# A change to a kernel

A Trainium2 kernel in raw Bass for eight cores. Each change is traced through the code before it is run; then its result is given, and at the end why.

## The inputs

From the reference program:

~~~python
D_MODEL = 1024
BATCH = 8
SEQ = 2048
DEPTH = 1
DEC_BATCH = 128
DEC_SEQ = 4
PAST_LEN = 16384
PAGE_SIZE = 128
D_MIX = D_MODEL
D_POOL = D_MIX // 2
D_CONV = D_MIX - D_POOL
POOL_WINDOWS = (2, 4, 8, 16)
N_POOL_GROUPS = len(POOL_WINDOWS)
POOL_GC = D_POOL // N_POOL_GROUPS
POOL_BUF = max(POOL_WINDOWS) - 1
N_CONV_HEADS = 8
CONV_HEAD_DIM = D_CONV // N_CONV_HEADS
CONV_W = 3
D_FF = 2816
D_IN_PROJ = D_POOL + 3 * D_CONV
RMS_EPS = 1e-6
kernel_name = 'hybrid_pool_shortconv_convffn_step'
def setup_inputs(seed: int = 0) -> dict:
    key = jax.random.key(seed)
    ks = jax.random.split(key, 24)
    f32 = jnp.float32
    nrm = lambda k, s, sc: jax.random.normal(k, s, f32) * sc
    return {
        'x_prompt': nrm(ks[0], (BATCH, SEQ, D_MODEL), 1.0),
        'x_sample': nrm(ks[1], (DEC_BATCH, DEC_SEQ, D_MODEL), 1.0),
        'state_pool': nrm(ks[2], (DEPTH, DEC_BATCH, POOL_BUF, D_POOL), 1.0),
        'state_conv': nrm(ks[3], (DEPTH, DEC_BATCH, CONV_W - 1, D_CONV), 1.0),
        'state_ffn': nrm(ks[4], (DEPTH, DEC_BATCH, CONV_W - 1, 2 * D_FF), 1.0),
        'c_prompt': nrm(ks[5], (BATCH, D_MODEL), 1.0),
        'c_sample': nrm(ks[6], (DEC_BATCH, D_MODEL), 1.0),
        'w_ada': nrm(ks[7], (DEPTH, D_MODEL, 6 * D_MODEL), 0.02),
        'b_ada': nrm(ks[8], (DEPTH, 6 * D_MODEL), 0.02),
        'g_pre_mix': 1.0 + nrm(ks[9], (DEPTH, D_MODEL), 0.05),
        'g_post_mix': 1.0 + nrm(ks[10], (DEPTH, D_MODEL), 0.05),
        'g_pre_ffn': 1.0 + nrm(ks[11], (DEPTH, D_MODEL), 0.05),
        'g_post_ffn': 1.0 + nrm(ks[12], (DEPTH, D_MODEL), 0.05),
        'w_in': nrm(ks[13], (DEPTH, D_MODEL, D_IN_PROJ), D_MODEL ** -0.5),
        'pool_w': nrm(ks[14], (DEPTH, N_POOL_GROUPS, POOL_GC, POOL_GC), POOL_GC ** -0.5),
        'pool_scale': 1.0 + nrm(ks[15], (DEPTH, D_POOL), 0.1),
        'conv_w': nrm(ks[16], (DEPTH, CONV_W, D_CONV), CONV_W ** -0.5),
        'w_out': nrm(ks[17], (DEPTH, D_MIX, D_MODEL), D_MIX ** -0.5),
        'ffn_w_up': nrm(ks[18], (DEPTH, D_MODEL, 2 * D_FF), D_MODEL ** -0.5),
        'ffn_conv_w': nrm(ks[19], (DEPTH, CONV_W, 2 * D_FF), CONV_W ** -0.5),
        'ffn_w_down': nrm(ks[20], (DEPTH, D_FF, D_MODEL), D_FF ** -0.5),
    }
~~~

## The kernel

This version passes the check below. Parts that the changes do not touch are left out, as marked.

~~~python
import numpy as np
from contextlib import ExitStack
import concourse.bass as bass
import concourse.mybir as mybir
from concourse.bass_utils import run_bass_kernel_spmd
F32 = mybir.dt.float32
BF16 = mybir.dt.bfloat16
AF = mybir.ActivationFunctionType
ALU = mybir.AluOpType
NCORES = 8
D = 1024
KC = 8
T = 2048
NS = 16
DS = 4
TS = NS * DS
# ... lines 17 to 21 left out
WIN = (2, 4, 8, 16)
PB = 15
NV = 196
V_GPRE = 0
V_GFFN = 8
V_BADA = 16
V_PSC = 48
# ... lines 29 to 34 left out
class Region:
# ... lines 36 to 40 left out
    def alias(self, olds):
        for o in olds:
            if o.w is not None:
                self.r.append(o.w)
            self.r.extend(o.r)
# ... lines 46 to 50 left out
class Op:
    __slots__ = ("eng", "fn", "deps", "order", "sig", "need", "dma", "sem", "n", "idx", "cost", "nbytes", "start", "fin")
# ... lines 53 to 59 left out
        self.eng = eng
# ... lines 61 to 67 left out
    def activation(self, out=None, in_=None, func=None, bias=None, scale=None, accum_out=None):
        self.us += 0.2 + 0.0008 * _free(in_) + (0.2 if accum_out is not None else 0.0) + (0.1 if scale is not None else 0.0)
# ... lines 70 to 79 left out
    def tensor_scalar(self, out, a, s1, s2, op0, op1=None):
        self._vec(out, 0.17, 0.0006)
# ... lines 82 to 93 left out
class Sched:
# ... lines 95 to 102 left out
        o.eng = eng
# ... lines 104 to 136 left out
    def op(self, eng, fn, reads=(), writes=(), deps=()):
        return self._mk(eng, fn, reads, writes, deps)
    def dma(self, eng, fn, sem, n, reads=(), writes=(), deps=()):
# ... lines 140 to 221 left out
    def emit(self, eng, e):
        waited = {}
        for o in self.ops[eng]:
# ... lines 225 to 229 left out
            for s, v in need.items():
                if waited.get(s, 0) < v:
# ... lines 232 to 247 left out
def mm_group(out_ap, lhs_list, rhs_list):
    def fn(e):
        n = len(lhs_list)
        inst = None
        for i in range(n):
            inst = e.matmul(out_ap, lhs_list[i], rhs_list[i], start=(i == 0), stop=(i == n - 1))
        return inst
    return fn
def mm_part(out_ap, lhs_list, rhs_list, first, last):
    def fn(e):
        n = len(lhs_list)
        inst = None
        for i in range(n):
            inst = e.matmul(out_ap, lhs_list[i], rhs_list[i], start=(first and i == 0), stop=(last and i == n - 1))
        return inst
    return fn
def tr_group(outs, ins, ident):
    def fn(e):
        inst = None
        for o, i in zip(outs, ins):
            inst = e.transpose(o, i, ident)
        return inst
    return fn
def build_program():
# ... lines 272 to 279 left out
    stp_d = din("st_pool", [128, 4 * NS * (PB + DS)])
# ... lines 281 to 286 left out
    pw_d = din("pool_w", [128, 512])
# ... lines 288 to 300 left out
    arena = es.enter_context(nc.sbuf_tensor("arena", [128, ARENA_BYTES // 2], BF16))
    cur = [0]
    place = {}
    def alloc(shape, dtype):
        esz = 4 if dtype == F32 else 2
        n = 1
        for s in shape[1:]:
            n *= s
        off = cur[0]
        cur[0] += (n * esz + 31) // 32 * 32
        assert cur[0] <= ARENA_BYTES, ("SBUF arena overflow", cur[0])
        ap = arena[:, off // 2: off // 2 + n * esz // 2]
        if dtype == F32:
            ap = ap.bitcast(F32)
        if len(shape) == 3:
            ap = ap.rearrange("p (a b) -> p a b", b=shape[2])
        elif len(shape) == 4:
            ap = ap.rearrange("p (a b c) -> p a b c", b=shape[2], c=shape[3])
        if shape[0] < 128:
            ap = ap[0:shape[0]]
        place[id(ap)] = (off, off + n * esz)
        return ap
    def overlap(lo, hi, olds):
        return [r for ap, regs in olds if place[id(ap)][0] < hi and lo < place[id(ap)][1] for r in regs]
    VECS = alloc([128, NV], F32)
    VD = alloc([128, 16], F32)
    CTS = alloc([128, KC, 18], F32)
    SC = alloc([128, KC, 18], BF16)
    G18 = alloc([18, D], F32)
    G1T = alloc([128, KC, 17], F32)
    S1T = alloc([128, KC, 17], F32)
# ... lines 332 to 335 left out
    INVC = alloc([128, 4, 16], F32)
# ... lines 337 to 350 left out
    TMP = alloc([128, D], F32)
    IDF = TMP[:, 0:128]
    h2a_off = cur[0]
    H2A = alloc([128, KC, 1024], BF16)
    end = cur[0]
    cur[0] = h2a_off
    ROWB1 = alloc([128, D], F32)
    ROWG1 = alloc([128, D], F32)
    assert cur[0] <= end
    cur[0] = end
    win_off = cur[0]
    WINP = alloc([128, KC, 512], BF16)
# ... lines 363 to 369 stand in the diff
    TT_ = [alloc([128, VW], F32) for _ in range(2)]
    SBW = NS * (PB + DS)
    TP = [alloc([128, SBW], F32) for _ in range(2)]
    QB = [alloc([128, 514], F32) for _ in range(4)]
    XC = alloc([128, 512], F32)
    ACC = alloc([128, 512], F32)
    VS = alloc([128, 4, NS, PB + DS], F32)
    QS = alloc([128, 4, NS, 2 + DS], F32)
    XCS = alloc([128, TS], F32)
    ACCS = alloc([128, TS], F32)
    XN1 = [alloc([128, D], BF16) for _ in range(4)]
    x_end = max(cur[0], x_off + 4 * 4096 + NPAIR * 2 * (1024 + TS))
# ... lines 382 to 386 left out
    PADA = [alloc([128, KC, 256], BF16) for _ in range(8)]
    assert cur[0] <= y_end
    cur[0] = y_end
    BYS = alloc([128, KC, TS], BF16)
    GT1P = alloc([128, D], F32)
    GT1S = alloc([128, D], F32)
    XN2 = [alloc([128, D], BF16) for _ in range(4)]
    p1_end = cur[0]
    XNS = QB[0].bitcast(BF16)[:, 0:D]
    G2COLS = 1024 + TS
# ... lines 397 to 401 left out
    TSB = [alloc([128, 4, TS], F32) for _ in range(2)]
# ... lines 403 to 421 left out
    PS = es.enter_context(nc.psum_tensor("ps", [128, 8, 512], F32))
    def psb(b):
        return PS[:, b, :].bitcast(BF16)
# ... lines 425 to 427 left out
    K = Sched()
    R = Region
    r_ps = [R("ps%d" % i) for i in range(8)]
# ... lines 431 to 436 left out
    r_tmp = R("tmp")
    r_vecs, r_vd, r_sc, r_idb, r_invc, r_eps = [R(n) for n in
                                                             ("vecs", "vd", "sc", "idb", "invc", "eps")]
    r_g1, r_s1, r_g2, r_s2 = R("g1"), R("s1"), R("g2"), R("s2")
    r_gt1, r_gt = R("gt1"), R("gt")
# ... lines 442 to 450 left out
    def release_xt(i):
        assert i not in xt_free
        xt_free.append(i)
# ... lines 454 to 477 left out
    def dma1(eng, out_ap, in_ap, reads=(), writes=(), sem=None, deps=()):
        return K.dma(eng, lambda e: [e.dma_start(out=out_ap, in_=in_ap)], sem if sem is not None else next_misc(), 1,
                     reads=reads, writes=writes, deps=deps)
    def flat(ap):
        return ap.rearrange("p k n -> p (k n)")
    def ring_load(src):
        i = ring_i[0] % RING_N
        ring_i[0] += 1
        dma1("pool", flat(RING[i]), src, writes=[r_ring[i]], sem=s_ring[i])
        return i
    def tile_rows(t):
        return (t * 128, 128) if t < 16 else (T, TS)
    ST_SS1, ST_RS1, ST_SSM, ST_RSM, ST_SS2, ST_RS2, ST_SSF, ST_RSF = range(8)
    r_stat = [[R("stat%d_%d" % (k, t)) for t in range(17)] for k in range(8)]
    def rms_act(src_ap, rows, k_ss, k_rs, t, src_regs, junk, r_junk):
        K.op("act", lambda e: e.activation(out=junk, in_=src_ap, func=AF.Square, accum_out=STAT[0:rows, k_ss, t:t + 1]),
             reads=src_regs, writes=[r_stat[k_ss][t], r_junk])
        K.op("act", lambda e: e.activation(out=STAT[0:rows, k_rs, t:t + 1], in_=STAT[0:rows, k_ss, t:t + 1],
                                           func=AF.Sqrt, bias=EPSB[0:rows, :], scale=1.0 / D),
# ... lines 497 to 500 left out
    def load_x(t, src_d, reads=(), deps=(), eng="sp"):
        r0, rows = tile_rows(t)
        xi = next_xt()
        dma1(eng, XT[xi][0:rows, :], src_d[r0:r0 + rows, :], reads=reads, writes=[r_xt[xi]], sem=s_xt[xi] if eng == "sp" else None, deps=deps)
        return xi
    dma1("sp", CTS, cT_d.rearrange("(kc p) s -> p kc s", p=128), writes=[r_sc])
    dma1("sp", IDF, ident_d, writes=[r_tmp])
    dma1("sp", VECS, vecs_d, writes=[r_vecs])
    r_poolw = R("poolw")
    r_win = [R("win%d" % i) for i in range(5)]
    r_wout = [R("wout%d" % i) for i in range(2)]
    r_xn1 = [R("xn1_%d" % i) for i in range(4)]
    r_xn2 = [R("xn2_%d" % i) for i in range(4)]
    r_xns = R("xns")
    xload = {}
    def h_load(t, eng="sp"):
        xload[t] = load_x(t, x_d, eng=eng)
    def h_buf(t):
        return (XN2[0], r_xn2[0]) if t == 16 else (XN1[t % 4], r_xn1[t % 4])
    def h_act(t):
        r0, rows = tile_rows(t)
        xi = xload[t]
        xn, r_xn = h_buf(t)
        rms_act(XT[xi][0:rows, :], rows, ST_SS1, ST_RS1, t, [r_xt[xi]], xn[0:rows, :], r_xn)
    def h_dve(t):
        r0, rows = tile_rows(t)
        xi = xload.pop(t)
        xn, r_xn = h_buf(t)
        rms_recip(rows, ST_RS1, t)
        if 8 <= t < 16:
            K.op("act", lambda e: e.activation(out=xn[0:rows, :], in_=XT[xi][0:rows, :], func=AF.Copy, scale=STAT[0:rows, ST_RS1, t:t + 1]),
                 reads=[r_xt[xi], r_stat[ST_RS1][t]], writes=[r_xn])
        else:
            K.op("dve", lambda e: e.tensor_scalar(xn[0:rows, :], XT[xi][0:rows, :], STAT[0:rows, ST_RS1, t:t + 1], None, ALU.mult),
                 reads=[r_xt[xi], r_stat[ST_RS1][t]], writes=[r_xn])
        release_xt(xi)
    for t in range(4):
        h_load(t)
    ada = {}
    r_pada = [R("pada%d" % i) for i in range(8)]
    def ada_src(vec, p):
        k = vec * 4 + p
        if vec < 2:
            return wada1_d[k * 128:(k + 1) * 128, :]
        return wada2_d[(k - 8) * 256:(k - 7) * 256, :].rearrange("(a q) n -> q a n", q=128)
    def ada_load(vec, p, deps=()):
        i = ada_i[0] % 2
# ... lines 548 to 564 stand in the diff
        for g, w in enumerate(WIN):
            for t in range(w - 1):
                inst = e.memset(INVC[:, g, t:t + 1], 1.0 / (t + 1))
            inst = e.memset(INVC[:, g, w - 1:16], 1.0 / w)
        return inst
    K.op("dve", _invc, writes=[r_invc])
    K.op("act", lambda e: e.activation(out=SC, in_=CTS, func=AF.Silu), reads=[r_sc], writes=[r_sc])
    K.op("dve", lambda e: e.tensor_copy(IDB, IDF), reads=[r_tmp], writes=[r_idb])
    def _vd(e):
        e.tensor_scalar(VD[:, 0:8], VECS[:, V_BADA + 8:V_BADA + 16], 1.0, None, ALU.add)
# ... lines 575 to 586 stand in the diff
    r_tp = [R("tp%d" % i) for i in range(2)]
    r_xc, r_acc, r_xcs, r_accs = R("xc"), R("acc"), R("xcs"), R("accs")
    r_vs = [R("vs%d" % i) for i in range(4)]
    r_qs = [R("qs%d" % i) for i in range(4)]
    r_rows1, r_rows2 = R("rows1"), R("rows2")
    r_hb = [[R("hb%d_%d" % (i, k)) for k in range(4)] for i in range(2)]
    r_hs = R("hs")
    r_by = [[R("by%d_%d" % (c, k)) for k in range(KC)] for c in range(4)]
    r_bys = [R("bys%d" % k) for k in range(KC)]
    def _z(e):
        inst = None
        for g in range(4):
            inst = e.memset(VB[g][:, 0:16], 0.0)
        for j in range(4):
            inst = e.memset(QB[j][:, 0:2], 0.0)
        for i in range(2):
            inst = e.memset(TP[i], 0.0)
        return inst
    K.op("pool", _z, writes=r_vb + r_qb + r_tp)
# ... lines 606 to 621 stand in the diff
        outs, ins = [], []
        for kk in range(2):
            for tt in range(4):
                outs.append(psb(bank)[:, kk * 512 + tt * 128:kk * 512 + (tt + 1) * 128])
                ins.append(xns[tt][:, (2 * gi + kk) * 128:(2 * gi + kk + 1) * 128])
        K.op("pe", tr_group(outs, ins, IDB), reads=r_xns_ + [r_idb], writes=[r_ps[bank]])
    def h_ev(gi, bank, eng, GT, ST, r_mod, dst, c0, r_dst):
        def f(e):
            inst = None
            for kk in range(2):
                kc = 2 * gi + kk
                o_, i_ = dst[:, kc, c0:c0 + 512], psb(bank)[:, kk * 512:(kk + 1) * 512]
                if eng == "act":
                    inst = e.activation(out=o_, in_=i_, func=AF.Identity, bias=ST[:, kc, 0:1], scale=GT[:, kc, 0:1])
                else:
                    inst = e.tensor_scalar(o_, i_, GT[:, kc, 0:1], ST[:, kc, 0:1], ALU.mult, ALU.add)
            return inst
        K.op(eng, f, reads=[r_ps[bank]] + r_mod, writes=[r_dst])
    def samp_tr_ev(bank, xn, r_xn, GT, ST, r_mod, dst, c0, r_dst):
        K.op("pe", tr_group([psb(bank)[:, kc * 128:kc * 128 + TS] for kc in range(KC)],
                            [xn[0:TS, kc * 128:(kc + 1) * 128] for kc in range(KC)], IDB[0:TS, 0:TS]),
             reads=[r_xn, r_idb], writes=[r_ps[bank]])
        src = psb(bank).rearrange("p (k n) -> p k n", k=KC)[:, :, 0:TS].rearrange("p k (s r) -> p k s r", r=DS)
        o_ = dst[:, :, c0:c0 + TS].rearrange("p k (s r) -> p k s r", r=DS)
        chain(K, "dve", [lambda e: e.tensor_tensor(o_, src, GT[:, :, 1:17].unsqueeze(3).to_broadcast([128, KC, NS, DS]), ALU.mult),
                         lambda e: e.tensor_tensor(o_, o_, ST[:, :, 1:17].unsqueeze(3).to_broadcast([128, KC, NS, DS]), ALU.add)],
              [r_ps[bank]] + r_mod, [r_dst])
    def h_T(c, gi, bank, eng):
        h_tr(gi, bank, XN1, r_xn1)
        h_ev(gi, bank, eng, G1T, S1T, [r_g1, r_s1], HB[c % 2], 0, r_hb[c % 2][gi])
    def ada_piece(vec, p, bank, dst, r_dst, bcol, gcol):
        wt, r_wt = ada.pop((vec, p))
        def f(e):
            inst = None
            for q in range(2):
                for kc in range(KC):
                    inst = e.matmul(PS[:, bank, q * 18:(q + 1) * 18], wt[:, kc, q * 128:(q + 1) * 128], SC[:, kc, :],
                                    start=(kc == 0), stop=(kc == KC - 1))
            return inst
        op = K.op("pe", f, reads=[r_wt, r_sc], writes=[r_ps[bank]])
        src = PS[:, bank, 0:36].rearrange("p (q s) -> p q s", q=2)[:, :, 0:17]
        d = dst[:, 2 * p:2 * p + 2, :]
        b = (VD if gcol is not None else VECS)[:, bcol + 2 * p:bcol + 2 * p + 2].unsqueeze(2).to_broadcast([128, 2, 17])
        fns = [lambda e: e.tensor_tensor(d, src, b, ALU.add)]
        if gcol is not None:
            g_ = VECS[:, gcol + 2 * p:gcol + 2 * p + 2].unsqueeze(2).to_broadcast([128, 2, 17])
            fns.append(lambda e: e.tensor_tensor(d, d, g_, ALU.mult))
        chain(K, "dve", fns, [r_ps[bank], r_vd, r_vecs], [r_dst])
        return op
    def gate_piece(vec, p, bank, rowb, rowg, r_rows, dstP, dstS, r_dst):
        wt, r_wt = ada.pop((vec, p))
        sl = slice(p * 256, (p + 1) * 256)
        K.op("pe", mm_group(PS[0:18, bank, 0:256], [SC[:, kc, :] for kc in range(KC)], [wt[:, kc, :] for kc in range(KC)]),
             reads=[r_wt, r_sc], writes=[r_ps[bank]])
        chain(K, "dve", [lambda e: e.tensor_tensor(G18[:, sl], PS[0:18, bank, 0:256], rowb[0:18, sl], ALU.add),
                         lambda e: e.tensor_tensor(G18[:, sl], G18[:, sl], rowg[0:18, sl], ALU.mult)],
              [r_ps[bank], r_rows], [r_g18])
        if p == 3:
            scr = dout("scr%d" % vec, [18, D])
            r_scr = R("scr%d" % vec)
            out_ops.append(dma1("sp", scr, G18, reads=[r_g18], writes=[r_scr]))
# ... lines 683 to 700 stand in the diff
    def mm_seq(jobs):
        def f(e):
            inst = None
            for (o_, l_, r_, st, sp_) in jobs:
# ... lines 705 to 712 stand in the diff
                 writes=[r_wout[hb]])
# ... lines 714 to 737 stand in the diff
        for lev in range(g + 1, 0, -1):
            sh = 1 << (lev - 1)
            bounds.append((sh, max(cur_lo, sh)))
            cur_lo = max(cur_lo - sh, 0)
        bounds.reverse()
        srcb, rsrc = V, rV
        for n_, (sh, lo_) in enumerate(bounds):
            dstb, rdst = TT_[n_ % 2], r_tt[n_ % 2]
            K.op("dve", lambda e, dstb=dstb, srcb=srcb, lo_=lo_, sh=sh: e.tensor_tensor(
                dstb[:, lo_:528], srcb[:, lo_:528], srcb[:, lo_ - sh:528 - sh], ALU.add), reads=[rsrc], writes=[rdst])
            srcb, rsrc = dstb, rdst
        Sw, rSw = srcb, rsrc
        Dt, rD = BY[c % 3][:, g, :], r_by[c][g]
        fns = [lambda e: e.scalar_tensor_tensor(Dt, Sw[:, 16:528], 1.0 / w, V[:, 16:528], ALU.mult, ALU.subtract)]
        if c == 0:
# ... lines 753 to 761 stand in the diff
            vf = VS[:, g, :, :].rearrange("p s r -> p (s r)")
            ps3 = PS[:, sbank, 0:TS]
            K.op("act", lambda e: e.activation(out=v3[:, :, PB:PB + DS], in_=ps3.rearrange("p (s r) -> p s r", r=DS),
                                               func=AF.Copy), reads=[r_ps[sbank]], writes=[r_vs[g]])
            srcb, rsrc = vf, r_vs[g]
            for n_ in range(g + 1):
                sh = 1 << n_
                lo_ = sh
                dstb, rdst = TP[n_ % 2], r_tp[n_ % 2]
                K.op("dve", lambda e, dstb=dstb, srcb=srcb, lo_=lo_, sh=sh: e.tensor_tensor(
                    dstb[:, lo_:SBW], srcb[:, lo_:SBW], srcb[:, lo_ - sh:SBW - sh], ALU.add), reads=[rsrc], writes=[rdst])
                srcb, rsrc = dstb, rdst
            s3 = srcb.rearrange("p (s r) -> p s r", r=PB + DS)
# ... lines 775 to 781 stand in the diff
        for hb in range(2):
            op = K.op("pe", mm_group(PS[:, b + hb, :], [POOLW[:, g, :]], [WOUT[:, g, hb * 512:(hb + 1) * 512]]),
                      reads=[r_poolw, r_wout[0]], writes=[r_ps[b + hb]])
        K.op("act", lambda e: e.activation(out=WOUT[:, g, :], in_=PS[:, b:b + 2, :].rearrange("p a n -> p (a n)"), func=AF.Copy),
             reads=[r_ps[b], r_ps[b + 1]], writes=[r_wfold[g]])
    def V_item(c, j, samp):
        bx, bc, bb = 2, 3, 4
        sbank = misc_bank() if samp else None
        for n_, bk in enumerate((bx, bc, bb)):
            K.op("pe", mm_seq(proj(c, bk, WINJ[j], 128 * n_, sbank, 64 * n_)),
                 reads=[r_win[1 + j]] + r_hb[c % 2] + ([r_hs] if samp else []),
                 writes=[r_ps[bk]] + ([r_ps[sbank]] if samp else []))
        w0 = VECS[:, V_CW + 0 * 4 + j:V_CW + 0 * 4 + j + 1]
        w1 = VECS[:, V_CW + 1 * 4 + j:V_CW + 1 * 4 + j + 1]
        w2 = VECS[:, V_CW + 2 * 4 + j:V_CW + 2 * 4 + j + 1]
        Q, rQ = QB[j], r_qb[j]
        K.op("act", lambda e: e.activation(out=XC, in_=PS[:, bx, :], func=AF.Copy), reads=[r_ps[bx]], writes=[r_xc])
        K.op("dve", lambda e: e.tensor_tensor(Q[:, 2:514], PS[:, bc, :], XC, ALU.mult), reads=[r_ps[bc], r_xc], writes=[rQ])
        K.op("act", lambda e: e.activation(out=ACC, in_=Q[:, 2:514], func=AF.Copy, scale=w2), reads=[rQ, r_vecs], writes=[r_acc])
        K.op("dve", lambda e: e.scalar_tensor_tensor(ACC, Q[:, 1:513], w1, ACC, ALU.mult, ALU.add), reads=[rQ, r_vecs], writes=[r_acc])
        K.op("dve", lambda e: e.scalar_tensor_tensor(ACC, Q[:, 0:512], w0, ACC, ALU.mult, ALU.add), reads=[rQ, r_vecs], writes=[r_acc])
        K.op("dve", lambda e: e.tensor_tensor(BY[c % 3][:, 4 + j, :], ACC, PS[:, bb, :], ALU.mult),
             reads=[r_acc, r_ps[bb]], writes=[r_by[c][4 + j]])
        if c < 3:
            K.op("act", lambda e: e.activation(out=Q[:, 0:2], in_=Q[:, 512:514], func=AF.Copy), reads=[], writes=[rQ])
        else:
            K.op("pool", lambda e: e.tensor_copy(NPC[:, j, PB:PB + 2], Q[:, 512:514]), reads=[rQ], writes=[r_npc[4 + j]])
        if samp:
            sb = PS[:, sbank, 0:3 * TS]
            q3 = QS[:, j, :, :]
            a3 = ACCS.rearrange("p (s r) -> p s r", r=DS)
            K.op("act", lambda e: e.activation(out=XCS, in_=sb[:, 0:TS], func=AF.Copy), reads=[r_ps[sbank]], writes=[r_xcs])
            K.op("dve", lambda e: e.tensor_tensor(q3[:, :, 2:6], sb[:, TS:2 * TS].rearrange("p (s r) -> p s r", r=DS),
                                                  XCS.rearrange("p (s r) -> p s r", r=DS), ALU.mult),
                 reads=[r_ps[sbank], r_xcs], writes=[r_qs[j]])
            K.op("act", lambda e: e.activation(out=a3, in_=q3[:, :, 2:2 + DS], func=AF.Copy, scale=w2),
                 reads=[r_qs[j], r_vecs], writes=[r_accs])
            chain(K, "dve", [
                lambda e: e.scalar_tensor_tensor(a3, q3[:, :, 1:1 + DS], w1, a3, ALU.mult, ALU.add),
                lambda e: e.scalar_tensor_tensor(a3, q3[:, :, 0:DS], w0, a3, ALU.mult, ALU.add)], [r_qs[j], r_vecs], [r_accs])
            K.op("dve", lambda e: e.tensor_tensor(BYS[:, 4 + j, :], ACCS, sb[:, 2 * TS:3 * TS], ALU.mult),
                 reads=[r_accs, r_ps[sbank]], writes=[r_bys[4 + j]])
# ... lines 824 to 827 left out
    def post_b1(t, b, xi, k_ss, k_rs, GTt, r_gtt, final):
        r0, rows = tile_rows(t)
        psv = PS[0:rows, b:b + 2, :].rearrange("p a n -> p (a n)")
        rms_act(psv, rows, k_ss, k_rs, t, [r_ps[b], r_ps[b + 1]], TMP[0:rows, :], r_tmp)
        rms_recip(rows, k_rs, t)
        K.op("dve", lambda e: e.scalar_tensor_tensor(TMP[0:rows, :], psv, STAT[0:rows, k_rs, t:t + 1], GTt[0:rows, :],
                                                     ALU.mult, ALU.mult),
             reads=[r_ps[b], r_ps[b + 1], r_stat[k_rs][t], r_gtt], writes=[r_tmp])
        K.op("dve",
             lambda e: e.tensor_tensor(XT[xi][0:rows, :], TMP[0:rows, :], XT[xi][0:rows, :], ALU.add),
             reads=[r_tmp], writes=[r_xt[xi]])
        return dma1("sp", y_d[r0:r0 + rows, :], XT[xi][0:rows, :], reads=[r_xt[xi]], writes=[r_yd[t]], sem=s_o_xt[xi])
    def O_mm(t, b):
        r0, rows = tile_rows(t)
        if t == 16:
            lhs = [BYS[:, kc, :] for kc in range(KC)]
            rr = r_bys
        else:
            lhs = [BY[(t // 4) % 3][:, kc, (t % 4) * 128:(t % 4 + 1) * 128] for kc in range(KC)]
            rr = r_by[t // 4]
        for hb in range(2):
            K.op("pe", mm_group(PS[0:rows, b + hb, :], lhs, [WOUT[:, kc, hb * 512:(hb + 1) * 512] for kc in range(KC)]),
                 reads=rr + r_wfold + [r_wout[1]], writes=[r_ps[b + hb]])
        GTt = GT1S if t == 16 else GT1P
        post_b1(t, b, oload[t], ST_SSM, ST_RSM, GTt, r_gt1, False)
    def b2_buf(t):
        return (XNS, r_xns) if t == 16 else (XN2[t % 4], r_xn2[t % 4])
# ... lines 855 to 858 left out
        rms_act(XT[xi][0:rows, :], rows, ST_SS2, ST_RS2, t, [r_xt[xi]], xn[0:rows, :], r_xn)
    def b2_dve(t):
        r0, rows = tile_rows(t)
        xi = oload.pop(t)
        xn, r_xn = b2_buf(t)
        rms_recip(rows, ST_RS2, t)
        K.op("dve", lambda e: e.tensor_scalar(xn[0:rows, :], XT[xi][0:rows, :], STAT[0:rows, ST_RS2, t:t + 1], None, ALU.mult),
             reads=[r_xt[xi], r_stat[ST_RS2][t]], writes=[r_xn])
        release_xt(xi)
    r_h2 = [[R("h2_%d_%d" % (c, k)) for k in range(4)] for c in range(4)]
    r_h2s = R("h2s")
    def h2_T(c, gi, bank, eng):
# ... lines 871 to 877 stand in the diff
            h2_T(c, gi, misc_bank(), "act" if gi < 3 else "dve")
    def o_tile(t, b):
        O_load(t)
        O_mm(t, b)
    def b2(t):
        b2_act(t)
        b2_dve(t)
# ... lines 885 to 936 stand in the diff
                    ada_piece(4, k, misc_bank(), G2T, r_g2, 8, V_GFFN)
                else:
                    ada_piece(3, k - 4, misc_bank(), S2T, r_s2, V_BADA + 16, None)
                if k < 6:
                    ada_load(*((4, k + 2) if k < 2 else (3, k - 2)))
        if n == 8:
            for t in (14, 15):
                h_load(t)
    p1x = ([(HB[i], r_hb[i]) for i in range(2)] + [(HS, [r_hs]), (POOLW, [r_poolw])] +
           [(ap, [rr]) for aps, rs in ((VB, r_vb), (TT_, r_tt), (TP, r_tp), (QB, r_qb), (XN1, r_xn1)) for ap, rr in zip(aps, rs)] +
           [(XC, [r_xc]), (ACC, [r_acc]), (XCS, [r_xcs]), (ACCS, [r_accs]), (VS, r_vs), (QS, r_qs)])
    for rr in [r for c in (2, 3) for r in r_h2[c]] + [r_h2s, r_gt]:
        rr.alias(r_win)
    r_xns.alias(r_qb[0:1] + r_qb[1:2])
    gate2 = [lambda p=p: gate_piece(5, p, 6 + p % 2, ROWB2, ROWG2, r_rows2, GTP, GTS, r_gt) for p in range(4)]
    ffn_wi = {}
    def ffn_load(gi, i):
        if i < NPAIR and (gi, i) not in ffn_wi:
            ffn_wi[(gi, i)] = ring_load(wup_d[i * 128:(i + 1) * 128, :])
    def state_out():
        out_ops.append(dma1("sp", nps_d, VS.rearrange("p a b c -> p (a b c)"), reads=r_vs, deps=[last_p]))
        out_ops.append(dma1("sp", ncs_d, QS.rearrange("p a b c -> p (a b c)"), reads=r_qs, deps=[last_p]))
        out_ops.append(dma1("sp", npc_d, flat(NPC), reads=r_npc))
# ... lines 960 to 966 left out
    p1x.append((QB[0], [r_xns]))
    for ap, rr in zip(TB2, r_t2):
        rr.alias(overlap(place[id(ap)][0], place[id(ap)][1], p1x))
    def g_alias(i):
# ... lines 971 to 974 left out
        r_g[i].alias(regs)
        r_gs[i // 2].alias(regs)
    for rr in r_usb + r_tsb:
        rr.alias(r_win)
# ... lines 979 to 984 left out
    p1y = ([(WOUT, r_wout + r_wfold), (BY[0], r_by[0] + r_by[3]), (BY[1], r_by[1]), (BYS, r_bys), (GT1P, [r_gt1]), (GT1S, [r_gt1])] +
           [(ap, [rr]) for ap, rr in zip(XN2, r_xn2)])
    def load_wdn(q):
        lo = place[id(WDN)][0] + q * 4 * D
        r_wdn[q].alias(overlap(lo, lo + 4 * D, p1y))
        dma1("pool", flat(WDN[:, 2 * q:2 * q + 2, :]), wdn_d[:, 2 * q * D:(2 * q + 2) * D], writes=[r_wdn[q]])
    def fw_of(kk, c):
        return VECS[:, V_FW + kk * NCH + c:V_FW + kk * NCH + c + 1]
    def corr_compute():
        w0 = VECS[:, V_FW:V_FW + NCH]
        w1 = VECS[:, V_FW + NCH:V_FW + 2 * NCH]
        tmp = TSB[0].rearrange("p c n -> p (c n)")[:, 0:NCH]
        h0, h1 = HALO[:, :, 0], HALO[:, :, 1]
        K.op("pool", lambda e: e.tensor_tensor(CORR[:, :, 1], h1, w0, ALU.mult), reads=r_halo + [r_vecs], writes=[r_corr])
        K.op("pool", lambda e: e.tensor_tensor(CORR[:, :, 0], h0, w0, ALU.mult), reads=r_halo + [r_vecs], writes=[r_corr])
        K.op("pool", lambda e: e.tensor_tensor(tmp, h1, w1, ALU.mult), reads=r_halo + [r_vecs], writes=[r_tsb[0]])
# ... lines 1001 to 1006 left out
    def ffn_group(gi, hook):
        samp = (gi == 1)
        Hx = H2B if samp else H2A
        h2r = [r for c in (2 * gi, 2 * gi + 1) for r in r_h2[c]] + ([r_h2s] if samp else [])
        fix = []
        def chunk(i, ab):
# ... lines 1013 to 1015 left out
            wi = ffn_wi[(gi, i)]
            b0 = next_pair()
            bs = 6 + pb % 2
            psv = PS[:, b0:b0 + 2, :].rearrange("p a n -> p (a n)")
            psx = PS[:, bs, q * TS:(q + 1) * TS]
            jobs = []
            for kc in range(KC):
# ... lines 1023 to 1302 left out
    return tuple(np.ascontiguousarray(a.astype(np.float32)) for a in (y_p, y_s, npp, ncp, nfp, nps, ncs, nfs))
~~~

## The check

Each version is built for the chip and then run in the instruction-level simulator with its race detector on. The run must end, and the outputs must be finite and agree with the reference within bounds. A version can fail by a data race, a semaphore race, a deadlock, NaN or inf, wrong values, a read of memory that it has not written, or a refusal by the build. The simulator fills memory that was never written with NaN and refuses most reads of bytes that still belong to an earlier tile.

## Change 1, to the kernel above

~~~diff
--- before.py
+++ after.py
@@ -363,7 +363,7 @@
     WINJ = [alloc([128, KC, 384], BF16) for _ in range(4)]
     x_off = cur[0]
     HB = [alloc([128, KC, 512], BF16) for _ in range(2)]
-    HS = alloc([128, KC, TS], BF16)
+    HS = alloc([128, KC, TS + 16], BF16)
     POOLW = alloc([128, 4, 128], BF16)
     VW = 528
     VB = [alloc([128, VW], F32) for _ in range(4)]
@@ -548,17 +548,19 @@
         ada_i[0] += 1
         dma1("pool", RING[i].rearrange("p (a k) n -> p a (k n)", k=4), ada_src(vec, p), writes=[r_ring[i]], sem=s_ring[i], deps=deps)
         ada[(vec, p)] = (RING[i], r_ring[i])
-    for v, vec in enumerate((1, 0)):
+    for p in range(4):
+        ada[(1, p)] = (PADA[4 + p], r_pada[4 + p])
+        ada[(0, p)] = (PADA[p], r_pada[p])
+    def pada_load(vec):
         for p in range(4):
-            dma1("pool", flat(PADA[v * 4 + p]), ada_src(vec, p), writes=[r_pada[v * 4 + p]])
-            ada[(vec, p)] = (PADA[v * 4 + p], r_pada[v * 4 + p])
+            ap, rr = ada[(vec, p)]
+            dma1("pool", flat(ap), ada_src(vec, p), writes=[rr])
+    pada_load(1)
     dma1("pool", flat(WINP), winp_d, writes=[r_win[0]])
     PWF = TMP[:, 128:128 + 512]
     r_pwf = R("pwf")
-    dma1("pool", PWF, pw_d, writes=[r_pwf])
     def winj_load(j):
         dma1("pool", flat(WINJ[j]), winj_d[j * 128:(j + 1) * 128, :], writes=[r_win[1 + j]])
-    winj_load(0)
     K.op("dve", lambda e: e.memset(EPSB, EPS), writes=[r_eps])
     def _invc(e):
         inst = None
@@ -575,12 +577,6 @@
         return e.tensor_scalar(VD[:, 8:16], VECS[:, V_BADA + 24:V_BADA + 32], 1.0, None, ALU.add)
     K.op("dve", _vd, reads=[r_vecs], writes=[r_vd])
     r_g18 = R("g18")
-    def _pw(e):
-        inst = None
-        for g in range(4):
-            inst = e.tensor_scalar(POOLW[:, g, :], PWF[:, g * 128:(g + 1) * 128], VECS[:, V_PSC + g:V_PSC + g + 1], None, ALU.mult)
-        return inst
-    K.op("dve", _pw, reads=[r_pwf, r_tmp, r_vecs], writes=[r_poolw])
     r_vb = [R("vb%d" % i) for i in range(4)]
     r_qb = [R("qb%d" % i) for i in range(4)]
     r_tt = [R("tt%d" % i) for i in range(2)]
@@ -606,16 +602,13 @@
     for t in range(4):
         h_act(t)
         h_dve(t)
-    h_load(16)
-    h_act(16)
-    h_dve(16)
-    winj_load(1)
-    h_load(4, "pool")
-    h_load(5, "pool")
-    winj_load(2)
-    h_load(6, "pool")
-    h_load(7, "pool")
-    winj_load(3)
+    for t in range(4, 8):
+        h_load(t, "pool")
+    pada_load(0)
+    winj_load(0)
+    dma1("pool", PWF, pw_d, writes=[r_pwf])
+    for j in range(1, 4):
+        winj_load(j)
     dma1("pool", VS.rearrange("p a b c -> p (a b c)"), stp_d, writes=r_vs)
     dma1("pool", QS.rearrange("p a b c -> p (a b c)"), stc_d, writes=r_qs)
     def h_tr(gi, bank, xns, r_xns_):
@@ -683,18 +676,20 @@
             K.dma("sp", lambda e: [e.dma_start(out=dstP, in_=scr[0:1, :].to_broadcast([128, D]))] +
                   [e.dma_start(out=dstS[r:TS:DS, :], in_=scr[1:1 + NS, :]) for r in range(DS)], next_misc(), 1 + DS,
                   reads=[r_scr], writes=[r_dst])
-    start_banks = [6, 7, 0, 1]
-    for gi in range(4):
-        h_tr(gi, start_banks[gi], XN1, r_xn1)
-    for p in range(4):
-        ada_piece(1, p, 4 + p % 2, G1T, r_g1, 0, V_GPRE)
-    for p in range(4):
-        ada_piece(0, p, 4 + p % 2, S1T, r_s1, V_BADA, None)
-    for gi in range(4):
-        h_ev(gi, start_banks[gi], ("act", "dve")[gi % 2], G1T, S1T, [r_g1, r_s1], HB[0], 0, r_hb[0][gi])
-    samp_tr_ev(2, XN2[0], r_xn2[0], G1T, S1T, [r_g1, r_s1], HS, 0, r_hs)
+    def h_ev0(gi, bank, eng, dst, r_dst):
+        def f(e):
+            inst = None
+            for kk in range(2):
+                kc = 2 * gi + kk
+                o_, i_ = dst[:, kc, 0:512], psb(bank)[:, kk * 512:(kk + 1) * 512]
+                if eng == "act":
+                    inst = e.activation(out=o_, in_=i_, func=AF.Copy, scale=G1T[:, kc, 0:1])
+                else:
+                    inst = e.tensor_scalar(o_, i_, G1T[:, kc, 0:1], None, ALU.mult)
+            return inst
+        K.op(eng, f, reads=[r_ps[bank], r_g1], writes=[r_dst])
     misc_b = [0]
-    misc_set = [[6, 7, 1]]
+    misc_set = [[6, 7, 0, 1]]
     def misc_bank():
         misc_b[0] += 1
         return misc_set[0][misc_b[0] % len(misc_set[0])]
@@ -705,8 +700,6 @@
                 inst = e.matmul(o_, l_, r_, start=st, stop=sp_)
             return inst
         return f
-    for rr in r_wout + [r for c in range(2) for r in r_by[c]]:
-        rr.alias(r_pada)
     def wout_load():
         for hb in range(2):
             dma1("pool", WOUT[:, 4 * hb:4 * hb + 4, :], wout_d[4 * hb * 128:(4 * hb + 4) * 128, :].rearrange("(k q) n -> q k n", q=128),
@@ -714,24 +707,34 @@
         K.dma("pool", lambda e: [e.dma_start(out=ROWB1[0:18, :], in_=rows_d[0:1, :].to_broadcast([18, D])),
                                  e.dma_start(out=ROWG1[0:18, :], in_=rows_d[1:2, :].to_broadcast([18, D]))], next_misc(), 2,
               writes=[r_rows1])
-    def proj(c, bank, wt, col0, sbank, scol):
+    def proj(c, bank, wt, col0, sbank, scol, ns=TS):
         jobs = []
         for kc in range(KC):
             w = wt[:, kc, col0:col0 + 128]
             jobs.append((PS[:, bank, :], w, HB[c % 2][:, kc, :], kc == 0, kc == KC - 1))
             if sbank is not None:
-                jobs.append((PS[:, sbank, scol:scol + TS], w, HS[:, kc, :], kc == 0, kc == KC - 1))
+                jobs.append((PS[:, sbank, scol:scol + ns], w, HS[:, kc, 0:ns], kc == 0, kc == KC - 1))
         return jobs
     p_n = [0]
     def P_item(c, g, samp):
+        op, sbank = P_mm(c, g, samp)
+        P_win(c, g, samp, sbank)
+        return op
+    def P_mm(c, g, samp):
         w = WIN[g]
         p_n[0] += 1
-        BP = 0 if p_n[0] <= 6 and p_n[0] % 2 == 0 else 5
+        BP = 2 if p_n[0] <= 8 and p_n[0] % 2 == 0 else 5
         sbank = misc_bank() if samp else None
-        op = K.op("pe", mm_seq(proj(c, BP, WINP, g * 128, sbank, 0)), reads=[r_win[0]] + r_hb[c % 2] + ([r_hs] if samp else []),
+        op = K.op("pe", mm_seq(proj(c, BP, WINP, g * 128, sbank, 0, TS + 16)), reads=[r_win[0]] + r_hb[c % 2] + ([r_hs] if samp else []),
                   writes=[r_ps[BP]] + ([r_ps[sbank]] if samp else []))
         V, rV = VB[g], r_vb[g]
+        if samp:
+            K.op("act", lambda e: e.activation(out=V[:, 0:16], in_=PS[:, sbank, TS:TS + 16], func=AF.Copy), reads=[r_ps[sbank]], writes=[rV])
         K.op("act", lambda e: e.activation(out=V[:, 16:528], in_=PS[:, BP, :], func=AF.Copy), reads=[r_ps[BP]], writes=[rV])
+        return op, sbank
+    def P_win(c, g, samp, sbank):
+        w = WIN[g]
+        V, rV = VB[g], r_vb[g]
         bounds = []
         cur_lo = 16
         scur = 0
@@ -753,9 +756,9 @@
             fns.append(lambda e: e.tensor_tensor(Sw[:, 16:32], Sw[:, 16:32], INVC[:, g, :], ALU.mult))
             fns.append(lambda e: e.tensor_tensor(Dt[:, 0:16], Sw[:, 16:32], V[:, 16:32], ALU.subtract))
         chain(K, "dve", fns, [rSw, rV, r_invc], [rD, rSw])
-        if c < 3:
+        if c in (0, 2):
             K.op("act", lambda e: e.activation(out=V[:, 1:16], in_=V[:, 513:528], func=AF.Copy), reads=[], writes=[rV])
-        else:
+        elif c == 3:
             K.op("pool", lambda e: e.tensor_copy(NPC[:, g, 0:PB], V[:, 513:528]), reads=[rV], writes=[r_npc[g]])
         if samp:
             v3 = VS[:, g, :, :]
@@ -775,7 +778,6 @@
             K.op("dve", lambda e: e.scalar_tensor_tensor(BYS[:, g, :].rearrange("p (s r) -> p s r", r=DS), s3[:, :, PB:PB + DS],
                                                          1.0 / w, v3[:, :, PB:PB + DS], ALU.mult, ALU.subtract),
                  reads=[rsrc, r_vs[g]], writes=[r_bys[g]])
-        return op
     r_wfold = [R("wfold%d" % g) for g in range(4)]
     def wfold(g):
         b = 0 if g % 2 == 0 else 6
@@ -871,7 +873,6 @@
         h_tr(gi, bank, XN2, r_xn2)
         dst, c0 = (H2A if c < 2 else H2B), (c % 2) * 512
         h_ev(gi, bank, eng, G2T, S2T, [r_g2, r_s2], dst, c0, r_h2[c][gi])
-    gate1 = [lambda p=p: gate_piece(2, p, p % 2, ROWB1, ROWG1, r_rows1, GT1P, GT1S, r_gt1) for p in range(4)]
     H2Areg = [r_h2[c][k] for c in range(2) for k in range(4)]
     def h2_all(c):
         for gi in range(4):
@@ -885,52 +886,96 @@
     later = {}
     def at(n, f):
         later.setdefault(n, []).append(f)
+    raw_banks = [6, 7, 0, 1]
+    for gi in range(4):
+        h_tr(gi, raw_banks[gi], XN1, r_xn1)
+    for p in range(4):
+        ada_piece(1, p, 4 + p % 2, G1T, r_g1, 0, V_GPRE)
+    for gi in range(4):
+        h_ev0(gi, raw_banks[gi], ("act", "dve")[gi % 2], HB[0], r_hb[0][gi])
+    for g in range(4):
+        P_mm(0, g, False)
+    for t in range(4, 8):
+        h_act(t)
+        h_dve(t)
+    for gi in range(4):
+        h_tr(gi, 3 + gi % 2, XN1, r_xn1)
+        h_ev0(gi, 3 + gi % 2, "act", HB[1], r_hb[1][gi])
+    h_load(16)
+    h_act(16)
+    h_dve(16)
+    for p in range(4):
+        ada_piece(0, p, 3 + p % 2, S1T, r_s1, V_BADA, None)
+    for g in range(4):
+        P_win(0, g, False, None)
+        P_mm(1, g, False)
+    for gi in range(4):
+        h_ev(gi, raw_banks[gi], ("act", "dve")[gi % 2], G1T, S1T, [r_g1, r_s1], HB[0], 0, r_hb[0][gi])
+    for gi in range(4):
+        h_T(1, gi, misc_bank(), ("act", "dve")[gi % 2])
+    samp_tr_ev(misc_bank(), XN2[0], r_xn2[0], G1T, S1T, [r_g1, r_s1], HS, 0, r_hs)
+    K.op("act", lambda e: e.activation(out=HS[:, :, TS:TS + 16], in_=HB[1][:, :, 496:512], func=AF.Copy), reads=r_hb[1], writes=[r_hs])
+    def _pw(e):
+        inst = None
+        for g in range(4):
+            inst = e.tensor_scalar(POOLW[:, g, :], PWF[:, g * 128:(g + 1) * 128], VECS[:, V_PSC + g:V_PSC + g + 1], None, ALU.mult)
+        return inst
+    K.op("dve", _pw, reads=[r_pwf, r_tmp, r_vecs], writes=[r_poolw])
+    for t in range(8, 12):
+        h_load(t, "pool")
+    for rr in r_wout:
+        rr.alias(r_pada[0:4])
+    for rr in [r for c in range(2) for r in r_by[c]]:
+        rr.alias(r_pada[4:8])
+    wout_load()
+    for p in range(2):
+        ada_load(2, p)
+    for k, (c, j) in enumerate(((0, 0), (1, 0), (0, 1), (1, 1), (0, 2), (0, 3), (1, 2), (1, 3))):
+        if k == 6:
+            for gi in range(4):
+                h_T(2, gi, misc_bank(), "act" if gi < 3 else "dve")
+        V_item(c, j, c == 1)
+        if k < 4:
+            P_win(1, k, False, None)
+        if k in (2, 3):
+            for t in (8, 9) if k == 2 else (10, 11):
+                h_act(t)
+                h_dve(t)
+    for p in range(4):
+        gate_piece(2, p, misc_bank(), ROWB1, ROWG1, r_rows1, GT1P, GT1S, r_gt1)
+        if p < 2:
+            ada_load(2, p + 2)
+        else:
+            ada_load(4, p - 2)
+        if p == 1:
+            for t in (12, 13):
+                h_load(t, "pool")
+    for g in range(4):
+        wfold(g)
+    misc_set[0] = [6, 7]
     LAG = 8
-    for n in range(16):
+    for n in range(8, 16):
         c, s = n // 4, n % 4
-        samp = (c == 1)
-        if n == 6:
-            misc_set[0] = [6, 7]
-        if 0 <= n - LAG:
-            o_tile(n - LAG, 0)
+        samp = (c == 2)
+        o_tile(n - LAG, 0)
         if n == LAG + 5:
             for rr in H2Areg:
                 rr.alias([r_rows1])
             h2_all(0)
         if 0 <= n - LAG - 1:
             b2(n - LAG - 1)
-        if c < 3:
-            for t in ({1: [0, 1], 2: [2, 3]} if c == 0 else {0: [0, 1], 1: [2, 3]}).get(s, []):
-                t = 4 * (c + 1) + t
+        if n in (8, 9):
+            for t in ((12, 13) if n == 8 else (14, 15)):
                 h_act(t)
                 h_dve(t)
-        if n == 2:
-            for t in range(8, 12):
-                h_load(t, "pool")
-            wout_load()
-            for p in range(2):
-                ada_load(2, p)
-        if n == 6:
-            for t in (12, 13):
-                h_load(t, "pool")
-        if c < 3 and s == (3 if c == 0 else 2):
+        if n == 10:
             for gi in range(4):
-                h_T(c + 1, gi, misc_bank(), "act" if gi < 3 else "dve")
+                h_T(3, gi, misc_bank(), "act" if gi < 3 else "dve")
         if n == 12:
             for rr in r_by[3]:
                 rr.alias(r_by[0])
         last_p = P_item(c, s, samp)
-        V_item(c, s, samp)
-        if n == 7:
-            for g in range(4):
-                wfold(g)
-        if n in (6, 7):
-            for p in (2 * (n - 6), 2 * (n - 6) + 1):
-                gate1[p]()
-                if p < 2:
-                    ada_load(2, p + 2)
-                else:
-                    ada_load(4, p - 2)
+        V_item(c, s, False)
         if 9 <= n < 13:
             for k in (2 * (n - 9), 2 * (n - 9) + 1):
                 if k < 4:
~~~

### Trace

1. Hunks in order.
   - `HS` widens from `TS` to `TS + 16` columns.
   - Vec 1 weights move to `PADA[4:8]` and vec 0 to `PADA[0:4]`. The vec 0, `PWF` and `WINJ` loads go later on the pool queue, after the loads of tiles 4..7.
   - `_pw` moves later. The old start block is replaced by `h_ev0`, which scales without the shift. `misc_set` becomes `[6, 7, 0, 1]`.
   - The early alias of WOUT/BY onto `r_pada` is removed and split later. `proj` gains `ns`. `P_item` splits into `P_mm` and `P_win`, with `BP` 2 or 5. The halo copy runs only for c in (0, 2).
   - `gate1` is removed. A new prologue handles chunks 0 and 1, with samples on c == 1 for V, and the main loop runs n = 8..15 with samples on c == 2 for P.

2. Is an unshifted pool input mathematically valid? Raw `HB` is xn·G1T for prompt column 0. The missing term `S1T[:, kc, 0]` is constant over the sequence, so it adds one constant per channel to V. P's output is mean minus V. For c = 0, tokens 0..15 use `INVC` = 1/(t+1) for t < w-1 and 1/w after, over a zero halo, so the sum holds exactly min(t+1, w) real terms. The constant cancels there, and in every full window too. The result is the same up to rounding.

3. Halos by hand. `_z` zeroes `V[:, 0:16]` for c = 0. `P_win(0, g)` ends by copying `V[:, 513:528]` raw into `V[:, 1:16]`, and `P_mm(1, g)` then writes `V[:, 16:528]` raw, so c = 1 is raw on both sides. Window 16 reaches back 15 columns, down to index 1. For c = 1 no halo is copied. At c = 2, V is shifted, so its halo must be shifted as well. `HS[:, :, TS:TS + 16]` is copied from `HB[1][:, :, 496:512]`, recorded after the `h_T(1, ...)` loop. `P_mm(2, g, True)` multiplies 80 columns and copies `PS[:, sbank, TS:TS + 16]` to `V[:, 0:16]`, tokens -16..-1. c = 2 copies a shifted halo to c = 3, and `NPC` takes V at c == 3 from shifted data. The state outputs carry the right constant.

4. Do the raw transposes survive in PSUM until the second evacuation? They sit in 6, 7, 0, 1. Between `h_tr` and `h_ev` the banks written are: `ada_piece(1)` 4, 5; `P_mm(0)` with p_n 1..4 giving 5, 2, 5, 2; chunk 1 transposes 3, 4; `ada_piece(0)` 3, 4; `P_mm(1)` with p_n 5..8 giving 5, 2, 5, 2. None touches 6, 7, 0, 1. The first `misc_bank()` is after the four `h_ev` calls. Every use names `r_ps[bank]`, so later reuse is ordered.

5. `HB` overwrites. `h_ev` on `HB[0]` writes `r_hb[0][gi]`, which `P_mm(0, g)` reads through `r_hb[c % 2]`; this is a recorded WAR. `HB[1]` raw is read by `P_mm(1, g)`, then `h_T(1)` transposes `XN1` again. `XN1` still holds tiles 4..7, since `h_act(8)` comes only at k == 2. `h_T(2)` at k == 6 overwrites `HB[0]`; V items for c = 0 are at k = 0, 2, 4, 5, all earlier. `h_T(3)` at n = 10 overwrites `HB[1]` after `V_item(1, 3)`. Tiles 12..15 are normalised at n = 8, 9.

6. V order per j: (0,0),(1,0); (0,1),(1,1); (0,2) k=4, (1,2) k=6; (0,3) k=5, (1,3) k=7. Each `QB[j]` halo goes from 0 to 1. Samples in V at c == 1 read `HS[:, kc, 0:64]` by the default `ns`, and `HS` is written beforehand.

7. `P_win(0, g)` writes `BY[0]` before the statement `rr.alias(r_pada[4:8])`. Is anything left unordered over these bytes? PADA takes 8 × 4096 = 32768 B. WOUT is 16384 B and each BY is 8192 B, so the split fits WOUT on `PADA[0:4]` and `BY[0..1]` on `PADA[4:8]`. The lines that place WOUT and BY are left out; the list `p1y` names WOUT, BY[0], BY[1] in that order. `PADA[4:8]` hold vec 1. Its last reader is the `ada_piece(1, p)` matmul, whose DVE chain writes `r_g1`. `h_ev0` reads `r_g1`, `P_mm(0)` reads `r_hb[0]`, the ACT copy fills V, and `P_win` reads rV before writing BY. The chain closes over all four pieces, because `r_g1` is written by each in turn. So the late alias leaves no hole for chunk 0's four P slots.

8. The other BY writes, from `V_item` and `P_win(1)`, come after the alias. `wout_load()` follows `rr.alias(r_pada[0:4])`, and all vec 0 pieces are recorded before it, so the WOUT DMA waits for them. `ada[(0, p)]` is registered early but its DMA names the same `r_pada[p]` before `ada_piece(0)` reads it.

9. `PWF` and `TMP`. `PWF` is written under `r_pwf`, and `_pw` reads `r_pwf` and `r_tmp`. The first later TMP writer is `post_b1` at n = 8, writing `r_tmp`, so it waits for `_pw`. No post step writes TMP between the new DMA position and `_pw`. `wfold` reads `r_poolw`.

10. XT slots. Tiles 0..3 are released before 4..7 load; 4..7 before 16; 8..11 load after 16 is released, and 12, 13 after 8..11. The peak is no higher than before, where 16 and 4..7 interleaved. The body of `next_misc` is left out; each call still goes through `K.dma`.

11. Ring and gates. `ada_load(2, 0..1)`, then gate p = 0 loads (2,2), p = 1 (2,3), p = 2 (4,0), p = 3 (4,1). At n = 9 `ada_piece(4, 0)` and `(4, 1)` are found. `ROWB1` lies in `H2A`; its readers finish under `r_rows1`, and `rr.alias([r_rows1])` at n == 13 precedes `h2_all(0)`.

12. PSUM in the loop: `o_tile` 0, 1; V 2, 3, 4; P 5, as p_n > 8; misc 6, 7. `sbank` is read by ACT for both V halo and VS, with no misc call between `P_mm` and `P_win`. Eighty fp32 columns stay within one bank, and the interleaved groups in `proj` lie in separate banks.

13. Space and operands. `HS` adds 256 B. The x area sums to 61312 B from `x_off`; with 22 pairs, `x_end`'s other term is 16384 + 22·2·1088 = 64256 B, so growth is absorbed. The later overlays of `TB2` and `WDN` use `overlap` with `place`. `h_ev0` uses ACT Copy from PSUM with a `[128,1]` scale, and the DVE form has one PSUM input; both are legal. `samp_tr_ev` splits only the last dimension of an `HS` slice, which the row stride of 80 permits.

14. Weighing. No certain fault appears. The riskiest new access is `P_win(0, g)` into `BY[0]` ahead of its alias, closed by `h_ev0`'s `reads=[r_ps[bank], r_g1]`; next is the c = 2 halo, closed by the `HS` tail copy. The remaining doubt is the unseen placement of WOUT and BY. The forecast is a pass.

Verdict before the run: it passes the check (chance of passing: 83 in 100).

### Result

The version passed the check.

## Why change 1 passed

A near version failed with a data race:

~~~text
RaceCondition: Single-core race (core 0)
READ(arena) without proper synchronization with prior op WRITE(arena) that updates misc27 to 16, but this READ only waited on misc27 >= 0. The prior op is SDMA packets on SWDGE queue 0 (qPoolDynamic) engines 0,1,2,3,4,5,6,7,8,9,10,11,12,13,14,15 (#23 on engine 0).
Prior Instruction I-7087 :  PL DMACopy out=[dt.bfloat16@arena_set+80224:[[105984, 128], [1024, 4], [1, 1024]]] in=[dt.float32@w_out_set:[[1024, 128], [131072, 4], [1, 1024]]] queue=qPoolDynamic mode=Copy oob_is_err=True cce_op=AluOpType.bypass single_packet=False ant_dge_precooked=False  update:S[misc27]+=16
[cut]
~~~

From that version to this one:

~~~diff
--- before.py
+++ after.py
@@ -610,4 +610,5 @@
     for j in range(1, 4):
         winj_load(j)
+    dma1("pool", VS.rearrange("p a b c -> p (a b c)"), stp_d, writes=r_vs)
     dma1("pool", QS.rearrange("p a b c -> p (a b c)"), stc_d, writes=r_qs)
     def h_tr(gi, bank, xns, r_xns_):
@@ -700,8 +701,4 @@
             return inst
         return f
-    for rr in r_wout:
-        rr.alias(r_pada[0:4])
-    for rr in [r for c in range(2) for r in r_by[c]]:
-        rr.alias(r_pada[4:8])
     def wout_load():
         for hb in range(2):
@@ -927,4 +924,8 @@
     for t in range(8, 12):
         h_load(t, "pool")
+    for rr in r_wout:
+        rr.alias(r_pada[0:4])
+    for rr in [r for c in range(2) for r in r_by[c]]:
+        rr.alias(r_pada[4:8])
     wout_load()
     for p in range(2):
@@ -950,5 +951,4 @@
             for t in (12, 13):
                 h_load(t, "pool")
-    dma1("pool", VS.rearrange("p a b c -> p (a b c)"), stp_d, writes=r_vs)
     for g in range(4):
         wfold(g)
~~~

The weakest point is storage that `PADA` shares with `WOUT` and `BY`. `Region.alias` takes a snapshot: it copies `o.w` and `o.r` as they stand at the call. Here `rr.alias(r_pada[0:4])` stands after all four `ada_piece(0, ...)` calls and just before `wout_load()`, so the `WOUT` DMAs inherit those matmul reads. The first `BY[0]` writes come before their alias. They are held by vec 1 matmul, then the DVE chain writing `r_g1`, then `h_ev0`, `P_mm(0)` and `P_win`.

In the near version both aliases stood before `wout_load` was even defined. By then only the pada DMAs were recorded, so each `o.r` was empty. The message names `I-7087`, whose source is `w_out_set` and whose output is one half of `WOUT`, and an arena READ that waited only for `misc27 >= 0`. The reader is cut from the message; it is likely a PE read of `PADA[0:4]` weights in `ada_piece(0, ...)`. The `VS` load also moved, but `I-7087` is not that load. The deciding rule comes from the printed `alias` code: an alias must follow the recording of the old tenant's last access, unless another dependency chain covers the new tenant's write.

On a chip. No chip run of this version is shown, and a pass in the simulator leaves that open.

The trace in hindsight. The forecast was right. Step 8 decided it: it notes that `wout_load()` follows the alias and that the vec 0 pieces are recorded before it, though it never says that `alias` takes a snapshot. Step 7 closes the early `BY[0]` writes. One false step, 10: "where 16 and 4..7 interleaved". In the old code `h_dve(16)` released tile 16 before `h_load(4, "pool")`, so they never overlapped. The recounts of 61312 B and 64256 B hold; the 22 pairs in step 13 rest on a left-out line. Step 7 rests on the left-out placement of `WOUT` and `BY`, and the pass settles that doubt for the simulator.

To carry over. When a change moves the last readers of a buffer whose bytes another tensor reuses, check that each snapshot-style `alias` call is still recorded after those readers and before the new tenant's first write, or that another dependency chain covers that write.
